# A change to a kernel

A Trainium2 kernel in Tile. Each change is traced through the code before it is run; then its result is given, and at the end why.

## The inputs

From the reference program:

~~~python
D_MODEL = 1024
BATCH = 1
SEQ = 1024
DEPTH = 1
DEC_BATCH = 8
DEC_SEQ = 8
PAST_LEN = 8192
PAGE_SIZE = 128
D_INNER = D_MODEL
HEAD_DIM = 64
N_HEADS = D_INNER // HEAD_DIM
N_GROUPS = 2
HEADS_PER_GROUP = N_HEADS // N_GROUPS
D_STATE = 128
CONV_WIDTH = 4
CONV_DIM = D_INNER + 2 * N_GROUPS * D_STATE
SSD_CHUNK = 128
D_POOL = D_MODEL // 2
POOL_WINDOWS = (2, 4, 8, 16)
N_POOL_GROUPS = len(POOL_WINDOWS)
POOL_GROUP = D_POOL // N_POOL_GROUPS
POOL_HIST = max(POOL_WINDOWS) - 1
N_BRANCHES = 2
EPS = 1e-6
IN_SPLITS = (D_INNER, CONV_DIM, N_HEADS, D_POOL, D_POOL, N_BRANCHES * D_MODEL)
D_IN_PROJ = sum(IN_SPLITS)
IN_OFFSETS = tuple(int(v) for v in np.cumsum(IN_SPLITS)[:-1])
kernel_name = 'hybrid_ssd_pool_gated_decoder_step'
F32 = jnp.float32
_first_inputs = setup_inputs
_narrow_inputs = setup_inputs
~~~

The reference program's inputs, by name, type and shape:

~~~text
x_prompt: float32 [1, 1024, 1024]
x_sample: float32 [8, 8, 1024]
state_conv: float32 [1, 8, 3, 1536]
state_ssm: float32 [1, 8, 16, 64, 128]
state_pool: float32 [1, 8, 15, 512]
norm_pre: float32 [1, 1024]
w_in: float32 [1, 1024, 5648]
conv_w: float32 [1, 4, 1536]
conv_b: float32 [1, 1536]
dt_bias: float32 [1, 16]
a_log: float32 [1, 16]
d_skip: float32 [1, 16]
ssm_norm: float32 [1, 1024]
w_branch_a: float32 [1, 1024, 1024]
pool_mix: float32 [1, 4, 128, 128]
pool_scale: float32 [1, 512]
w_branch_b: float32 [1, 512, 1024]
w_out: float32 [1, 1024, 1024]
norm_post: float32 [1, 1024]
~~~

## The kernel

This version passes the check below. Parts that the changes do not touch are left out, as marked.

~~~python
from collections import defaultdict
from contextlib import ExitStack
import concourse.bass as bass
import concourse.tile as tile
from concourse import mybir
from concourse._compat import with_exitstack
from concourse.masks import make_identity
F32 = mybir.dt.float32
F32R = mybir.dt.float32r
I32 = mybir.dt.int32
AF = mybir.ActivationFunctionType
ALU = mybir.AluOpType
# ... lines 13 to 23 left out
HIST = 15
# ... lines 25 to 30 left out
def hybrid_decoder_step(
    ctx: ExitStack,
    tc: tile.TileContext,
    x_prompt, x_sample, state_conv, state_ssm, state_pool, norm_pre, w_in, conv_w, conv_b,
    dt_bias, a_log, d_skip, ssm_norm, w_branch_a, pool_mix, pool_scale, w_branch_b, w_out, norm_post,
    yp, ys, conv_p, ssm_p, pool_p, conv_s, ssm_s, pool_s,
):
    nc = tc.nc
    ctx.enter_context(tc.manual_schedule())
    cst = ctx.enter_context(tc.tile_pool(name="cst", bufs=1))
    sm = ctx.enter_context(tc.tile_pool(name="sm", bufs=6))
    zp = ctx.enter_context(tc.tile_pool(name="zp", bufs=ZP))
    rp = ctx.enter_context(tc.tile_pool(name="rp", bufs=6))
    wp = ctx.enter_context(tc.tile_pool(name="wp", bufs=2))
    dp = ctx.enter_context(tc.tile_pool(name="dp", bufs=1, space=bass.MemoryType.DRAM))
    px = ctx.enter_context(tc.tile_pool(name="px", bufs=2, space=bass.MemoryType.PSUM))
    uid = [0]
    def nm(s):
        uid[0] += 1
        return f"{s}_{uid[0]}"
    big = [Slots(zp, "z", ZP)]
    owner = {}
    def zt(shape=(128, LT), dt=F32):
        for s in big:
            if s.free:
                s.free -= 1
                t = s.pool.tile(list(shape), dt, tag=s.tag, name=nm(s.tag))
                owner[id(t)] = (s, t)
                return t
        raise AssertionError("no slot is free")
    def zfree(*ts):
        for t in ts:
            owner.pop(id(t))[0].free += 1
    def rt(n=384):
        return rp.tile([128, 512], F32, tag="r", name=nm("r"))[:, 0:n]
    def mt(shape, dt=F32):
# ... lines 67 to 73 stand in the diff
    def split(hi, lo, src, eng=None):
        nc.scalar.copy(hi, src)
        (eng or nc.vector).tensor_tensor(lo, src, hi.bitcast(F32), op=ALU.subtract)
    def bc(ap, n):
        return ap.unsqueeze(len(ap.shape)).to_broadcast(list(ap.shape) + [n])
    main, pe, post = [], defaultdict(list), defaultdict(list)
    def at(slot, fn, *args, key=1):
        post[slot].append((key, len(post[slot]), fn, args))
    def at_pe(slot, fn, *args, first=False):
        pe[slot].insert(0 if first else len(pe[slot]), (fn, args))
    mtags = ["m0"]
    def psum_main():
        t = mtags.pop(0)
        mtags.append(t)
        return bank(t)
    class Slab:
        def __init__(self, src, col, kn):
            self.src, self.col, self.kn = src, col, kn
        def dma(self, raw=None):
            self.raw = wp.tile([128, 8, 128], F32, tag="raw", bufs=1, name=nm("raw")) if raw is None else raw
            nc.sync.dma_start(self.raw[:, 0:self.kn],
                              self.src.rearrange("(k p) e -> p k e", p=128)[:, 0:self.kn, self.col:self.col + 128])
        def conv(self, eng=None):
            self.hi = wp.tile([128, 8, 128], F32R, tag="whi", name=nm("whi"))
            self.lo = wp.tile([128, 8, 128], F32R, tag="wlo", name=nm("wlo"))
            n = self.kn
            split(self.hi[:, 0:n], self.lo[:, 0:n], self.raw[:, 0:n], eng)
        def w(self, k, p):
            return (self.lo if p == 2 else self.hi)[:, k]
    slabs = []
    def group3(slab, c, rhs):
        a, b = CHUNKS[c]
        box = {}
        def emit():
            ps = box["ps"] = psum_main()
            for k in range(slab.kn):
# ... lines 110 to 121 left out
    hp_ctx = tc.tile_pool(name="hp", bufs=1)
    hpool = hp_ctx.__enter__()
# ... lines 124 to 127 left out
    sb_ctx = tc.tile_pool(name="sb", bufs=1, side="right")
    sb = sb_ctx.__enter__()
    hst = sb.tile([128, 4, 256], F32, name="hst")
    es = sb.tile([128, 8, NS], F32, name="es")
    s0_ctx = tc.tile_pool(name="s0", bufs=1, side="right")
    s1 = s0_ctx.__enter__()
    cur = {}
    def stl(shape, tag, bufs):
        return cur["s"].tile(shape, F32, tag=tag, bufs=bufs, name=nm(tag))
# ... lines 137 to 141 left out
    def rsqrt(dst, ssq, n, scale):
        nc.gpsimd.tensor_scalar(dst, ssq, scale, EPS, op0=ALU.mult, op1=ALU.add)
# ... lines 144 to 151 left out
    hd = {}
    def N(t):
        n = 128 if t < 8 else NS
        sq, rs = tiny([128, 1]), tiny([128, 1])
        xn = s1.tile([128, D_MODEL], F32, tag="xn", bufs=4, name=nm("xn"))
        nc.scalar.activation(xn[0:n], xts[t][0:n], AF.Square, accum_out=sq[0:n])
        rsqrt(rs[0:n], sq[0:n], n, 1.0 / D_MODEL)
        hd[t] = (n, xts[t], rs, xn, slice(128 * t, 128 * t + n))
    def scale(t, eng, parts):
        n, xt, rs, xn, _ = hd[t]
# ... lines 162 to 166 left out
    def scale2(t):
        n, xt, rs, xn, _ = hd[t]
# ... lines 169 to 171 left out
    def head_T(t, hf):
        n, xn = hd[t][0], hd[t][3]
        ps = hd[t, hf] = bank(("xb", "pyo", "pst")[t % 3])
# ... lines 175 to 177 left out
    def head_E(t, hf):
        n, sl = hd[t][0], hd[t][4]
        src = hd[t, hf].rearrange("p (k n) -> p k n", k=4)[:, :, 0:n]
        split(Hhi[:, 4 * hf:4 * hf + 4, sl], Hlo[:, 4 * hf:4 * hf + 4, sl], src)
    steps = {"N": N, "S": lambda t: scale(t, nc.vector, 1), "D": lambda t: scale(t, nc.vector, 2),
             "G": lambda t: scale2(t),
             "T": lambda t: head_T(t, 0), "U": lambda t: head_T(t, 1), "E": lambda t: head_E(t, 0), "F": lambda t: head_E(t, 1)}
# ... lines 185 to 189 left out
    dsk = ct([128, 8], "dsk")
    ba = mt([128, 2, 16])
    bias_b, na = ba[:, 0], ba[:, 1]
    histc = [sm.tile([128, 6, 24], F32, tag="hist", bufs=2, name=nm("histc")) for _ in range(2)]
# ... lines 194 to 215 left out
    def hist_dma():
        for hf in range(2):
            hr = pbox["h", hf] = s1.tile([24, 768], F32, tag="xn", bufs=4, name=nm("xn"))
            nc.sync.dma_start(hr, state_conv[0].rearrange("b k c -> (b k) c")[:, 768 * hf:768 * hf + 768])
        for q in range(2):
            nc.sync.dma_start(dsk[64 * q:64 * q + 64],
                              d_skip[0].rearrange("(j q) -> q j", q=2)[q].partition_broadcast(64),
                              allow_slow_non_contiguous=True)
        nc.sync.dma_start(bias_b, dt_bias[0].partition_broadcast(128))
        nc.sync.dma_start(na, a_log[0].partition_broadcast(128))
    def params_T():
        ps = bank("pst")
        nc.tensor.transpose(ps[:, 0:72], pbox["p"], ident[0:72, 0:72])
        nc.vector.tensor_scalar(par[:, 0:60], ps[:, 0:60], 0.5, None, op0=ALU.mult)
        nc.vector.tensor_copy(par[:, 60:72], ps[:, 60:72])
    def hist_T():
        for hf in range(2):
            ps = bank("pst")
            for i in range(6):
                nc.tensor.transpose(ps[:, 24 * i:24 * i + 24], pbox["h", hf][:, 128 * i:128 * i + 128], ident[0:24, 0:24])
            nc.vector.tensor_copy(histc[hf], ps[:, 0:144].rearrange("p (i k) -> p i k", i=6))
        nc.scalar.activation(na, na, AF.Exp)
        nc.vector.tensor_scalar(na, na, -1.0, None, op0=ALU.mult)
    X, Bt, Ct = [None] * 8, [None] * 2, [None] * 2
    class Conv:
        def __init__(self, i):
            self.i, self.slab = i, Slab(w_in[0], C_X + 128 * i, 8)
            self.R, self.A = {}, {}
        def alloc(self):
            o = self.o = zt()
            i = self.i
            if i < 8:
                X[i] = o
            elif i < 10:
                Bt[i - 8] = o
            else:
                Ct[i - 10] = o
        def group(self, c):
# ... lines 254 to 260 stand in the diff
            i = self.i
            n = min(b, LP) - a
            w = n if c < 2 else n + 88
            ps = box["ps"]
            if c == 0:
                self.alloc()
            R = self.R[c] = rt(3 + w)
            if c == 0:
                nc.gpsimd.memset(R[:, 0:3], 0.0)
            else:
                m = CHUNKS[c - 1][1] - CHUNKS[c - 1][0]
                nc.gpsimd.tensor_copy(R[:, 0:3], self.R[c - 1][:, m:m + 3])
            nc.scalar.copy(R[:, 3:3 + n], ps[:, 0:n])
            if c == 2:
                Rs = R[:, 3 + n:].rearrange("p (b q) -> p b q", q=11)
                nc.gpsimd.tensor_copy(Rs[:, :, 0:3], histc[i // 6][:, i % 6].rearrange("p (b k) -> p b k", b=8))
# ... lines 277 to 283 stand in the diff
            w = A.shape[1]
            for k in range(1, 4):
                nc.vector.scalar_tensor_tensor(A, R[:, k:k + w], cw(k, i), A, op0=ALU.mult, op1=ALU.add)
        def fin(self, c):
            a, b = CHUNKS[c]
            n = min(b, LP) - a
            A = self.A[c]
            T = rt(A.shape[1])
            nc.scalar.activation(T, A, AF.Tanh)
            nc.vector.scalar_tensor_tensor(self.o[:, a:a + n], T[:, 0:n], 1.0, A[:, 0:n], op0=ALU.add, op1=ALU.mult)
            if c == 2:
                v = lambda t: bass.AP(t.tensor, t[:, n + 3:n + 4].offset, [list(t.ap[0]), [11, 8], [1, 8]])
                nc.vector.scalar_tensor_tensor(self.o[:, LP:LT].rearrange("p (b t) -> p b t", b=8), v(T), 1.0, v(A),
                                               op0=ALU.add, op1=ALU.mult)
    dtv = ct([128, 9, 16], "dtv")
    acm = ct([128, 9, 16], "acm")
    dte = ct([128, 9, 16], "dte")
    cdec = ct([128, 9, 16], "cdec")
    dscr = dp.tile([2, 128, 128], F32, name="dscr")
    dss = dp.tile([2, 16, NS], F32, name="dss")
    class DtStep:
        def load(self):
            self.w = s1.tile([128, 8, 32], F32, tag="dst", name="dst")
            nc.gpsimd.memset(self.w, 0.0)
            nc.sync.dma_start(self.w[:, :, 0:16], w_in[0].rearrange("(k p) e -> p k e", p=128)[:, :, C_DT:C_DT + 16])
        def sums(self, k):
            self.h[k] = zt()
            (nc.gpsimd if k % 2 else nc.vector).tensor_tensor(self.h[k], Hhi[:, k].bitcast(F32), Hlo[:, k].bitcast(F32), op=ALU.add)
        def group(self):
            box = {}
            self.h = [None] * 8
            def emit():
                for c, (a, b) in enumerate(CHUNKS):
                    ps = box[c] = bank(("m0", "pyo", "pyo")[c])
                    for k in range(8):
                        i = k % 4
                        nc.tensor.matmul(ps[32 * i:32 * i + 32, 0:b - a], self.w[:, k], self.h[k][:, a:b], start=k < 4,
                                         stop=k > 3, tile_position=(0, 32 * i))
                zfree(*self.h)
            main.append(emit)
            t = len(main) - 1
            for k in range(8):
                at(t - (4, 4, 3, 3, 3, 2, 2, 2)[k], self.sums, k, key=0.5)
            at(t + 1, self.evac, box, key=0)
            at_pe(t + 3, self.tok)
            at(t + 3, self.softplus)
            at_pe(t + 5, self.cums)
            at(t + 5, self.cums_post)
            at_pe(t + 6, self.rowsT)
            at(t + 6, self.rows_post, key=4)
            at(t + 7, self.store)
            at(t + 8, common_a, key=6)
            at(t + 9, common_b, key=6)
            at(t + 11, common_c, key=6)
        def evac(self, box):
            self.dtr = zt()
            self.tmp = zt((128, 5, 9, 16))
            nc.gpsimd.memset(self.tmp[64:128, 0, 8], 0.0)
# ... lines 342 to 348 stand in the diff
            zfree(self.dtr)
        def softplus(self):
            v, tt, u, e, r = (self.tmp[:, i] for i in range(5))
            self.adt = v
            for i, p in enumerate(self.pd):
                n, m = (128, 4) if i < 2 else (NS, 1)
                d = v[0:n, 4 * i:4 * i + m]
                nc.vector.tensor_reduce(d, p[0:n, 0:128 * m].rearrange("p (t i h) -> p t h i", t=m, i=4)[:, :, 0:16],
                                        axis=mybir.AxisListType.X, op=ALU.add)
                nc.vector.tensor_tensor(d, d, bias_b[0:n].unsqueeze(1).to_broadcast([n, m, 16]), op=ALU.add)
            nc.scalar.activation(tt, v, AF.Abs)
            nc.scalar.activation(tt, tt, AF.Exp, scale=-1.0)
            nc.vector.tensor_scalar(u, tt, 1.0, None, op0=ALU.add)
            nc.vector.tensor_scalar(e, u, 1.0, None, op0=ALU.subtract)
            nc.vector.tensor_tensor(e, tt, e, op=ALU.subtract)
            nc.vector.reciprocal(r, u)
            nc.vector.tensor_tensor(e, e, r, op=ALU.mult)
            nc.scalar.activation(u, u, AF.Ln)
            nc.vector.tensor_tensor(e, e, u, op=ALU.add)
            nc.vector.scalar_tensor_tensor(dtv, v, 0.0, e, op0=ALU.max, op1=ALU.add)
            nc.vector.tensor_tensor(v, dtv, na.unsqueeze(1).to_broadcast([128, 9, 16]), op=ALU.mult)
        def cums(self):
            ps = self.pc = bank("pst")
            nc.tensor.matmul(ps[:, 0:128], tri, self.adt[:, 0:8], start=True, stop=True)
            nc.tensor.matmul(ps[:, 128:144], btri, self.adt[:, 8], start=True, stop=True)
            nc.tensor.matmul(ps[:, 144:272], ones, self.adt[:, 0:8], start=True, stop=True)
            nc.tensor.matmul(ps[:, 272:288], bones, self.adt[:, 8], start=True, stop=True)
        def cums_post(self):
            ps = self.pc
            flat = lambda a: a.rearrange("p t h -> p (t h)")
            nc.vector.tensor_copy(flat(acm), ps[:, 0:144])
            nc.scalar.activation(flat(cdec), ps[:, 144:288], AF.Exp)
            nc.vector.tensor_tensor(flat(dte), ps[:, 144:288], flat(acm), op=ALU.subtract)
            nc.scalar.activation(dte, dte, AF.Exp)
        def rowsT(self):
            p = self.pr = bank("pst")
            nc.tensor.transpose(p[:, 0:128], acm[:, 0:8].rearrange("p t h -> p (t h)"), ident)
            nc.tensor.transpose(p[0:16, 128:192], acm[0:64, 8], ident[0:64, 0:64])
            zfree(self.tmp)
        def rows_post(self):
            self.r, p = zt((128, 2, 192)), self.pr
            for n, sl in ((128, slice(0, 128)), (16, slice(128, 192))):
                nc.vector.tensor_copy(self.r[0:n, 0, sl], p[0:n, sl])
                nc.scalar.activation(self.r[0:n, 1, sl], p[0:n, sl], AF.Exp)
        def store(self):
            for i in range(2):
                nc.sync.dma_start(dscr[i], self.r[:, i, 0:128])
                nc.sync.dma_start(dss[i], self.r[0:16, i, 128:192])
            zfree(self.r)
    BTs, CBs = {}, {}
    class Unit:
        def __init__(self, c, u):
            self.c, self.u, self.g = c, u, u // 2
            self.cols = slice(128 * c, 128 * c + 128)
            self.hd = slice(4 * u, 4 * u + 4)
            self.rows = slice(16 * c + 4 * u, 16 * c + 4 * u + 4)
        def place(self, t):
            at(t - 4, self.load_a, key=-5)
            at(t - 3, self.decay, key=9)
            at(t - 1, self.load_e, key=-13 if self.g else -4)
            at(t - 2, self.mask, key=1)
            if self.u % 2 == 0 and self.c == 0:
# ... lines 411 to 418 stand in the diff
            at_pe(t, self.mats)
            at(t, self.fade, key=-1)
            at(t, self.out, key=0.2)
            at(t, self.state, key=0.4)
            if self.c == 7:
                at_pe(t + 2, self.endT)
                at(t + 2, self.end)
        def bcT(self, c, p=None):
            p = self.pb = bank("xb") if p is None else p
            cols = slice(128 * c, 128 * c + 128)
            B, C = Bt[self.g][:, cols], Ct[self.g][:, cols]
            nc.tensor.transpose(p[:, 256:384], B, ident)
            nc.tensor.matmul(p[:, 384:512], B, C, start=True, stop=True)
        def bc_post(self, c):
            p = self.pb
            B = BTs[c, self.g] = mt([128, 2, 128], F32R)
            split(B[:, 0], B[:, 1], p[:, 256:384])
            CB = CBs[c, self.g] = stl([128, 128], "cb", 4)
            nc.vector.tensor_tensor(CB, p[:, 384:512], tri, op=ALU.mult)
        def load_a(self):
            if self.g and self.c % 5 > 2:
                q = 512 * (self.u % 2)
                self.A = smp["z"][self.c % 5 - 3][:, q:q + 512].rearrange("p (h l) -> p h l", h=4)
            else:
                self.A = stl([128, 4, 128], "sa", 5)
            nc.sync.dma_start(self.A, dscr[0, self.rows].partition_broadcast(128))
        def load_e(self):
            if self.c:
                self.E = stl([128, 2, 128], "se", 4)
                for q in range(2):
                    src = dscr[1, self.rows].rearrange("(i q) l -> q i l", q=2)[q]
                    nc.sync.dma_start(self.E[64 * q:64 * q + 64], src.partition_broadcast(64))
        def xT(self):
            p = self.px = bank("xb")
            for i in range(2):
                nc.tensor.transpose(p[:, 128 * i:128 * i + 128], X[2 * self.u + i][:, self.cols], ident)
            if self.u % 2 == 0 and self.c < 7:
                self.bcT(self.c + 1, p)
        def prep(self):
            v = lambda t: t.rearrange("p (a h q) -> p a h q", h=4, q=64)
            if self.g and self.c % 3 == 2:
                x0, xx = rt(256), rt(512)
            else:
# ... lines 462 to 471 stand in the diff
            A = self.A
            for h in range(4):
                hh = 4 * self.u + h
                nc.scalar.activation(A[:, h], A[:, h], AF.Relu, bias=acm[:, self.c, hh:hh + 1], scale=-1.0)
            nc.scalar.activation(A, A, AF.Exp, scale=-1.0)
        def mask(self):
            A = self.A
            nc.gpsimd.tensor_tensor(A, A, CBs[self.c, self.g].unsqueeze(1).to_broadcast([128, 4, 128]), op=ALU.mult)
        def mats(self):
            py = self.py = bank("pyo")
            x0, A = self.x0, self.A
            hs = hst[:, self.u]
            for i in range(2):
                for q in range(2):
                    nc.tensor.matmul(py[64 * q:64 * q + 64, 128 * i:128 * i + 128], x0[:, 2 * i + q], A[:, 2 * i + q], start=True, stop=True)
            if self.c:
                for i in range(2):
                    nc.tensor.matmul(py[:, 256 + 128 * i:384 + 128 * i], hs[:, 128 * i:128 * i + 128], Ct[self.g][:, self.cols], start=True, stop=True)
            self.ps = bank("pst")
            B = BTs[self.c, self.g]
            for i, (a, b) in enumerate(((0, 0), (0, 1), (1, 0))):
                nc.tensor.matmul(self.ps[:, 0:256], B[:, a], self.xx[:, b].rearrange("p h q -> p (h q)"), start=i == 0, stop=i == 2)
        def fade(self):
            if self.c:
                hv = hst[:, self.u].rearrange("p (h q) -> p h q", h=4)
                nc.gpsimd.tensor_tensor(hv, hv, bc(cdec[:, self.c, self.hd], 64), op=ALU.mult)
        def state(self):
            hs = hst[:, self.u]
            if self.c == 0:
                nc.vector.tensor_copy(hs, self.ps[:, 0:256])
            else:
                nc.vector.tensor_tensor(hs, hs, self.ps[:, 0:256], op=ALU.add)
        def out(self):
# ... lines 505 to 516 stand in the diff
            for i in range(2):
                nc.tensor.transpose(p[:, 128 * i:128 * i + 128], hst[:, self.u, 128 * i:128 * i + 128], ident)
        def end(self):
            so = mt([128, 2, 128])
            nc.vector.tensor_copy(so, self.pe[:, 0:256].rearrange("p (i n) -> p i n", i=2))
            u = self.u
            dst = ssm_p[0, 0].rearrange("h p n -> (h p) n")[256 * u:256 * u + 256].rearrange("(i r) n -> r i n", i=2)
            nc.sync.dma_start(dst, so)
    SC = slice(LP, LT)
    smp = {}
    zs = ct([128, 8, NS], "zs")
    def common_a():
        for q in range(2):
            src = dss[1].rearrange("(i q) l -> q i l", q=2)[q]
            nc.sync.dma_start(es[64 * q:64 * q + 64], src.partition_broadcast(64))
        M = smp["M"] = zt((64, 16, NS))
        nc.sync.dma_start(M, dss[0].partition_broadcast(64))
    def common_b():
        M = smp["M"]
        nc.vector.tensor_tensor(M, M, bc(acm[0:64, 8], NS), op=ALU.subtract)
        nc.vector.tensor_scalar(M, M, 0.0, None, op0=ALU.min)
    def common_c():
        nc.scalar.activation(smp["M"], smp["M"], AF.Exp)
    def common_pe(g):
        p = smp["p"] = bank("pst")
        nc.tensor.transpose(p[0:64, 0:128], Bt[g][:, SC], ident)
        nc.tensor.matmul(p[0:64, 128:192], Bt[g][:, SC], Ct[g][:, SC], start=True, stop=True)
    def common_post(g):
        p, M = smp["p"], smp["M"]
        bst = smp["B", g] = ct([64, 128], f"bst{g}")
        nc.scalar.copy(bst, p[0:64, 0:128])
        cm = mt([64, 64])
        nc.vector.tensor_tensor(cm, p[0:64, 128:192], btri[0:64, 0:64], op=ALU.mult)
        mg_ = M[:, 8 * g:8 * g + 8]
        nc.gpsimd.tensor_tensor(mg_, mg_, cm.unsqueeze(1).to_broadcast([64, 8, NS]), op=ALU.mult)
    def pad_c(g):
# ... lines 553 to 557 left out
    class Pair:
        def __init__(self, j):
            self.j, self.g = j, j // 4
        def place(self, t):
# ... lines 562 to 567 left out
            at_pe(t - 2, self.T)
            at(t - 2, self.prep, key=2)
            if self.j % 4 == 0:
# ... lines 571 to 573 left out
                at(t - 1, self.xsplit, key=0)
# ... lines 575 to 581 left out
        def bk(self):
# ... lines 583 to 585 left out
            for hf in range(2):
                r = slice(32 * hf, 32 * hf + 32)
                m = bc(bm[r, 4 * hf:4 * hf + 4], 128)
# ... lines 589 to 591 left out
        def T(self):
            self.pt = [bank("xb"), bank("xb")]
            for b in range(8):
                nc.tensor.transpose(self.pt[b // 4][:, 128 * (b % 4):128 * (b % 4) + 128], self.h0[:, b], ident)
        def xT(self):
            p = self.px = bank("pst")
            for i in range(4):
                nc.tensor.transpose(p[0:64, 128 * i:128 * i + 128], X[self.j + i][:, SC], ident)
        def xprep(self):
            x0 = smp["x0", self.g] = rt(512)[0:64]
            hh = slice(8 * self.g, 8 * self.g + 8)
            v = lambda a: a.rearrange("p (h q) -> p h q", h=8)
            nc.vector.tensor_tensor(v(x0), v(self.px[0:64]), bc(dtv[0:64, 8, hh], 64), op=ALU.mult)
        def xsplit(self):
            x0 = smp["x0", self.g]
            x1 = rt(512)[0:64]
# ... lines 608 to 610 left out
            nc.vector.tensor_tensor(v(x1), v(x0), bc(dte[0:64, 8, hh], 64), op=ALU.mult)
            for hf in range(2):
                r = slice(32 * hf, 32 * hf + 32)
                for i in range(2):
                    nc.scalar.copy(S[32 * i:32 * i + 32, hf], x1[r])
                nc.vector.tensor_tensor(S[64:96, hf], x1[r], S[r, hf].bitcast(F32), op=ALU.subtract)
        def prep(self):
# ... lines 618 to 624 left out
            nc.gpsimd.tensor_tensor(self.h0, self.h0, bc(dec, 128), op=ALU.mult)
        def mats(self):
            j, cs = self.j, smp["C", self.g]
            py = self.py = bank("pyo")
            for b in range(8):
                c = b % 4
                nc.tensor.matmul(py[32 * c:32 * c + 32, 0:128], cs[:, b], self.hT[:, b],
                                 start=b < 4, stop=b > 3, tile_position=(0, 32 * c))
            self.pn = [bank("pst"), bank("pst")]
            for hf in range(2):
                nc.tensor.matmul(self.pn[hf], smp["xs"][:, hf, 128 * (j % 4):128 * (j % 4) + 128],
                                 smp["K"][:, hf].rearrange("p b n -> p (b n)"), start=True, stop=True)
        def evac(self):
            self.y2 = mt([128, 128])
            nc.scalar.copy(self.y2, self.py[:, 0:128])
        def state(self):
            for hf in range(2):
                hv = self.h0[:, 4 * hf:4 * hf + 4].rearrange("p b n -> p (b n)")
                nc.vector.tensor_tensor(hv, hv, self.pn[hf], op=ALU.add)
        def fold(self):
            j, py = self.j, self.py
            for q in range(2):
                nc.tensor.matmul(py[64 * q:64 * q + 64, 128:192], smp["x0", self.g][:, 64 * (2 * (j % 4) + q):64 * (2 * (j % 4) + q) + 64],
                                 smp["M"][:, 2 * j + q], start=True, stop=True)
            nc.tensor.transpose(py[:, 0:128], self.y2, ident)
        def out(self):
            j, py = self.j, self.py
            tm = mt([128, NS])
            xv = X[j][:, SC]
            v = lambda t: t.rearrange("p (f c t) -> p f c t", f=2, c=4)
            nc.vector.tensor_tensor(v(tm), py[:, 0:128].rearrange("p (c f t) -> p f c t", c=4, t=8)[:, 0:2], v(es[:, j]), op=ALU.mult)
            nc.vector.tensor_tensor(tm, py[:, 128:192], tm, op=ALU.add)
            nc.vector.scalar_tensor_tensor(xv, xv, dsk[:, j:j + 1], tm, op0=ALU.mult, op1=ALU.add)
        def store(self):
            j = self.j
            nc.sync.dma_start(ssm_s[0, :, 2 * j:2 * j + 2].rearrange("b h p n -> (h p) b n"), self.h0)
    class ZTile:
        def __init__(self, j):
            self.j, self.slab = j, Slab(w_in[0], C_Z + 128 * j, 8)
        def group(self, c):
            t, box = group3(self.slab, c, hrhs)
            at(t + 1, self.gate, c, box, key=2)
            return t
        def gate(self, c, box):
            a, b = CHUNKS[c]
            n = min(b, LP) - a
# ... lines 671 to 679 stand in the diff
    class Norm:
        def __init__(self, g):
            self.g = g
        def place(self, sq, sm, rs, sc):
            for c in range(3):
                at(sq[c], self.squares, c, key=3)
                at_pe(sm[c], self.sums, c, first=self.g == 0 and c == 1)
                at(sm[c], self.collect, c, key=0)
            at(rs, self.rstd, key=1)
            for c in range(3):
                at(sc[c] - 1, self.diag, c, key=-6)
                at_pe(sc[c], self.spread, c)
                at(sc[c] + (self.g == 0 and c == 2), self.scale, c, key=3)
        def squares(self, c):
            a, b = CHUNKS[c]
            s = self.s = rt(b - a)
            nc.scalar.activation(s, X[4 * self.g][:, a:b], AF.Square)
            for i in range(1, 4):
                q = rt(b - a)
                nc.scalar.activation(q, X[4 * self.g + i][:, a:b], AF.Square)
                nc.vector.tensor_tensor(s, s, q, op=ALU.add)
            self.h = [rt(b - a).bitcast(F32R) for _ in range(2)]
            split(self.h[0], self.h[1], s)
        def sums(self, c):
            p = self.p = bank("pst" if self.g or c == 1 else "pyo")
            for i in range(2):
                nc.tensor.matmul(p[:, 0:CHUNKS[c][1] - CHUNKS[c][0]], ones_r, self.h[i], start=i == 0, stop=i == 1)
        def collect(self, c):
            if c == 0:
                self.rs = tiny([128, 9])
            t = CTILES[c]
            m = min(len(t), 3)
            d = rt(512).rearrange("p (t n) -> p t n", n=128)
            nc.vector.tensor_tensor(d[:, 0:m], self.p[:, 0:128 * m].rearrange("p (t n) -> p t n", n=128),
                                    ident.unsqueeze(1).to_broadcast([128, m, 128]), op=ALU.mult)
            nc.vector.tensor_reduce(self.rs[:, t[0]:t[0] + m], d[:, 0:m], axis=mybir.AxisListType.X, op=ALU.add)
            if c == 2:
                nc.vector.tensor_tensor(d[:, 3, 0:64], self.p[:, 384:448], ident[:, 0:64], op=ALU.mult)
                nc.vector.tensor_reduce(self.rs[:, 8:9], d[:, 3, 0:64], axis=mybir.AxisListType.X, op=ALU.add)
# ... lines 719 to 723 left out
        def diag(self, c):
            t = CTILES[c]
            n = CHUNKS[c][1] - CHUNKS[c][0]
            self.d = [rt(n).bitcast(F32R) for _ in range(2)]
            m = min(len(t), 3)
            for i, eng in enumerate((nc.vector, nc.gpsimd)):
                v = self.rh[:, 9 * i + t[0]:9 * i + t[0] + m].bitcast(F32)
                eng.tensor_tensor(self.d[i][:, 0:128 * m].rearrange("p (t n) -> p t n", t=m),
                                  ident.unsqueeze(1).to_broadcast([128, m, 128]), bc(v, 128), op=ALU.mult)
                if c == 2:
                    eng.tensor_tensor(self.d[i][:, 384:448], ident[:, 0:64], bc(self.rh[:, 9 * i + 8].bitcast(F32), 64), op=ALU.mult)
        def spread(self, c):
            p = self.pb = bank("xb")
# ... lines 737 to 739 left out
        def scale(self, c):
# ... lines 741 to 743 left out
            for j in list(g4) + [None]:
                if j is not None:
                    if c == 0:
                        yhl[j] = (zt(dt=F32R), zt(dt=F32R))
                    v[j] = rt(b - a)
# ... lines 749 to 757 left out
    def branch_a0(m):
        slab = Slab(w_branch_a[0, 0:512], 128 * m, 4)
        def fin(c, box):
# ... lines 761 to 763 left out
            nc.vector.tensor_copy(mg[m][:, a:b], box["ps"][:, 0:b - a])
        for c in range(3):
            t, box = group3(slab, c, yrhs(0))
            at(t + 1, fin, c, box, key=-1)
    sgs = {}
    def gate_a(m):
        slab = Slab(w_in[0], C_GA + 128 * m, 8)
        def fin(c, box):
# ... lines 772 to 774 left out
            s = sgs[m, c] = rt(b - a) if m else sgs["z"][:, a:b]
            nc.scalar.activation(s, box["ps"][:, 0:b - a], AF.Sigmoid)
        for c in range(3):
            t, box = group3(slab, c, hrhs)
            at(t + 1, fin, c, box, key=2)
        return t
    def branch_a1(m):
        slab = Slab(w_branch_a[0, 512:1024], 128 * m, 4)
        def fin(c, box):
            a, b = CHUNKS[c]
            v = mg[m][:, a:b]
            nc.vector.tensor_tensor(v, box["ps"][:, 0:b - a], v, op=ALU.add)
# ... lines 787 to 789 left out
        for c in range(3):
            t, box = group3(slab, c, yrhs(4))
            at(t + 1, fin, c, box, key=2)
# ... lines 793 to 805 left out
    def pool_T():
        p = bank("pst")
        for k in range(4):
            nc.tensor.transpose(p[:, 120 * k:120 * k + 120], pool["r"][:, 128 * k:128 * k + 128], ident[0:120, 0:120])
        for k in range(0, 4, 2):
            h = sm.tile([128, 2, 120], F32, tag="hist", bufs=2, name=nm("histp"))
# ... lines 812 to 815 left out
    class Pool:
# ... lines 817 to 837 left out
        def windows(self, c, box):
# ... lines 839 to 844 left out
            U = rt(HIST + n)
# ... lines 846 to 859 left out
            while s < w:
                e = 2 * s - 1
                T = rt(HIST + n)
                nc.vector.tensor_tensor(T[:, e:], S[:, e:], S[:, e - s:HIST + n - s], op=ALU.add)
                S = T
# ... lines 865 to 873 left out
            if c == 2:
                S, s = Us, 1
                while s < w:
                    e = 2 * s - 1
                    T = mt([128, 8, 23])
                    nc.vector.tensor_tensor(T[:, :, e:], S[:, :, e:], S[:, :, e - s:23 - s], op=ALU.add)
                    S = T
# ... lines 881 to 885 left out
        def stT(self):
            p = self.p = bank("pst")
# ... lines 888 to 933 left out
    def gate_b(m, prev=None):
        slab = Slab(w_in[0], C_GB + 128 * m, 8)
        def fin(c, box):
# ... lines 937 to 940 left out
        for c in range(3):
# ... lines 942 to 944 left out
            at(t + 1, fin, c, box, key=2)
        return t
    mhl = [None] * 8
    def branch_b(m):
        slab = Slab(w_branch_b[0], 128 * m, 4)
        def fin(c, box):
            a, b = CHUNKS[c]
            v, s = mg[m][:, a:b], sgb[m][:, a:b]
            nc.vector.tensor_tensor(s, box["ps"][:, 0:b - a], s, op=ALU.mult)
            nc.vector.tensor_tensor(v, v, s, op=ALU.add)
            if c == 2:
                zfree(sgb[m])
        for c in range(3):
            t, box = group3(slab, c, lambda k, p: yb[k][1 if p == 1 else 0])
            at(t + 1, fin, c, box, key=2)
# ... lines 960 to 974 left out
    def H(i):
        nc.tensor.matmul(bank("m0")[:, 0:128], ident, ident, start=True, stop=True)
    def R(e):
        nb = bank("m0")
        nc.tensor.matmul(nb, ones[0:1], nrow[:, 512 * e:512 * e + 512], start=True, stop=True)
        nc.vector.tensor_copy(npre[:, 512 * e:512 * e + 512], nb)
    steps.update({"H": H, "R": R, "W": lambda i: cv[i].slab.conv(nc.gpsimd), "V": lambda i: cv[i].slab.conv(nc.vector),
                  "P": lambda i: params_T(), "K": lambda i: consts()})
    plan = ("R0 N0 R1 H0 N1 D0 H0 T0 U0 S1 N2 H0 S2 T1 N3 U2 T2 F0 W0 S3 E0 U1 E1 H0 T3 H0 U3 N4 F1 D4 W1 | "
            "T4 E2 E3 F2 N5 E4 N6 S5 P0 S6 F3 U4 F4 | "
            "U5 T5 | "
            "T6 N7 F5 K0 U6 D7 T7 E5 | "
            "N8 S8 T8 U7 E7 U8 E6 E8 F6 F8 F7")
    for slot, part in enumerate(plan.split("|")):
        for w in part.split():
            fn, n = steps[w[0]], int(w[1])
            if slot:
                at_pe(slot, fn, n)
            else:
                fn(n)
    for c in range(3):
        for i in range(2):
            cv[i].group(c)
    at_pe(5, hist_T)
    at(1, zfree, raw1, key=9)
    at(0, cv[8].slab.dma, key=5)
    dts = DtStep()
    at(3, dts.load, key=5)
    at(2, hist_dma, key=5)
    at(5, zfree, npre, key=9)
    for i in (8, 10, 2, 3):
        for c in range(3):
            cv[i].group(c)
        if i == 8:
            dts.group()
    p2 = len(main)
    for i in (9, 11, 4, 5, 6, 7):
        for c in range(3):
            cv[i].group(c)
# ... lines 1014 to 1022 stand in the diff
            smp["z"] = [zt(), zt()]
        else:
            smp["z"] += [zt(), zt(dt=F32R)]
# ... lines 1026 to 1031 stand in the diff
        for c in range(3):
            zts[j].group(c)
    for c in range(8):
        for q in range(2):
            Unit(c, 2 + q).place(p3 + 3 + c + q)
    def open_s():
        s0_ctx.__exit__(None, None, None)
        cur["c"] = tc.tile_pool(name="s1", bufs=1, side="right")
        cur["s"] = cur["c"].__enter__()
    at(9, open_s, key=9)
    def swap_s():
        cur["c"].__exit__(None, None, None)
        smp["ctx"] = tc.tile_pool(name="s2", bufs=1, side="right")
        cur["s"] = smp["ctx"].__enter__()
        reuse(1)
    at(p3 + 11, swap_s, key=0.8)
    p4 = len(main)
    for j in range(4, 8):
        for c in range(3):
            zts[j].group(c)
    def gate_s(j):
        xv = X[j][:, SC]
        nc.vector.scalar_tensor_tensor(xv, xv, 0.5, zs[:, j], op0=ALU.mult, op1=ALU.mult)
    for j in range(8):
        pr = Pair(j)
        pr.tx = p3 + 13 + j // 4
        t = p3 + 15 + j + j // 4
        pr.place(t)
        at(max(t + 1, p3 + 3 * j + 3), gate_s, j, key=8)
    def end_s():
        smp["ctx"].__exit__(None, None, None)
        sb_ctx.__exit__(None, None, None)
        zfree(smp["M"], *smp["z"])
        zq = ctx.enter_context(tc.tile_pool(name="zq", bufs=ZQ, side="right"))
        big.append(Slots(zq, "q", ZQ))
    at(p3 + 24, end_s, key=2)
    Norm(0).place((p3 + 15, p3 + 17, p3 + 20), (p3 + 17, p3 + 19, p3 + 22), p3 + 22, (p3 + 24, p3 + 25, p3 + 26))
# ... lines 1069 to 1072 left out
    at(p5, tags, "m0", "pyo", key=9)
# ... lines 1074 to 1088 left out
    def conv_state(hf):
        p0, p1 = bank("xb"), bank("xb")
# ... lines 1091 to 1128 left out
    def open_t():
        hp_ctx.__exit__(None, None, None)
        tp = tbox["p"] = ctx.enter_context(tc.tile_pool(name="tp", bufs=1))
# ... lines 1132 to 1135 left out
    def wo_dma(k):
        wraw[k] = [rt(512), rt(512)]
# ... lines 1138 to 1143 left out
    at(p8, open_t, key=0)
    for k in range(2):
        at(p8, wo_dma, k, key=4)
# ... lines 1147 to 1157 left out
        at(p9, msplit, m, key=9)
# ... lines 1159 to 1162 left out
    at(p9, npost_dma, key=10)
    class Out:
# ... lines 1165 to 1179 left out
                    nc.tensor.matmul(box["ps"][:, 0:b - a], lh, rh[k][:, a:b], start=k == 0 and i == 0,
                                     stop=k == 7 and rh is Wlo)
        def tail(self, t, e, box):
            at(t + 1, self.half, e, box, key=1)
            if e == len(self.parts) - 1:
                at(t + 1, self.fin, key=2)
# ... lines 1186 to 1196 left out
        def half(self, e, box):
# ... lines 1198 to 1201 left out
            if self.t == 8:
                v = rt(b - a)
                nc.scalar.copy(v[0:n], box["ps"][64:64 + n, 0:b - a])
                nc.vector.tensor_tensor(v[0:n], v[0:n], ps, op=ALU.add)
                ps = v[0:n]
            sq = self.sq[0:n]
            nc.scalar.activation(self.o[0:n, a:b], ps, AF.Square, scale=1.0 / 32, accum_out=sq[:, e:e + 1])
            nc.vector.tensor_tensor(self.o[0:n, a:b], ps, npost["t"][0:n, a:b], op=ALU.mult)
            if e == 0:
                nc.gpsimd.tensor_scalar(sq[:, 0:1], sq[:, 0:1], EPS, None, op0=ALU.add)
            elif e == 1 and len(self.parts) == 3:
                nc.gpsimd.tensor_tensor(sq[:, 0:1], sq[:, 0:1], sq[:, 1:2], op=ALU.add)
        def fin(self):
            n, e = self.n, len(self.parts) - 1
            rs, sq = self.rs[0:n], self.sq[0:n]
            nc.gpsimd.tensor_tensor(rs, sq[:, 0:1], sq[:, e:e + 1], op=ALU.add)
            nc.gpsimd.tensor_tensor(rs, rs, half[0:n, 0:1], op=ALU.pow)
            cut = ((0, 512, 0), (512, 1024, 0)) if e == 1 else ((0, 256, 1), (256, 640, 0), (640, 1024, 0))
            for a, b, w in cut:
                o, x = self.o[0:n, a:b], self.x[0:n, a:b]
                if w:
                    nc.scalar.activation(o, o, AF.Copy, scale=rs)
                    nc.gpsimd.tensor_tensor(o, o, x, op=ALU.add)
                else:
                    nc.vector.scalar_tensor_tensor(o, o, rs, x, op0=ALU.mult, op1=ALU.add)
                (nc.scalar if w else nc.sync).dma_start(outs[self.t][:, a:b], o)
            zfree(self.x, self.o)
    ot = [Out(t) for t in range(9)]
    boxes = [(o, e, {}) for o in ot[:2] for e in range(2)]
    for ks in (range(3), range(3, 8)):
        main.append(lambda ks=ks: [o.mats(e, box, ks) for o, e, box in boxes])
    for o, e, box in boxes:
        if e == 0:
            at(p9 + 1, o.load, key=5)
        o.tail(p9 + 1, e, box)
    at(p9 - 1, tags, "m0", "pyo", "xb", "pst", key=9)
    for t in (2, 8, 3, 4, 5, 6, 7):
        ot[t].place()
    sl = slabs
    for n in range(2, len(sl)):
        tp_, prev = sl[n - 1]
        t_conv = tp_ if n > 2 else 4
# ... lines 1244 to 1249 stand in the diff
        if t < len(main):
            main[t]()
        for _, _, fn, args in sorted(post[t], key=lambda x: x[:2]):
            fn(*args)
_INS = ['x_prompt', 'x_sample', 'state_conv', 'state_ssm', 'state_pool', 'norm_pre', 'w_in', 'conv_w', 'conv_b',
        'dt_bias', 'a_log', 'd_skip', 'ssm_norm', 'w_branch_a', 'pool_mix', 'pool_scale', 'w_branch_b', 'w_out', 'norm_post']
_OUTS = [((1, 1024, 1024), 'float32'), ((8, 8, 1024), 'float32'), ((1, 1, 3, 1536), 'float32'),
         ((1, 1, 16, 64, 128), 'float32'), ((1, 1, 15, 512), 'float32'), ((1, 8, 3, 1536), 'float32'),
         ((1, 8, 16, 64, 128), 'float32'), ((1, 8, 15, 512), 'float32')]
def kernel(**inputs):
    import numpy as _np
    import concourse.bacc as _bacc
    import concourse.tile as _tile
    from concourse import mybir as _mybir
    from concourse.bass_utils import run_bass_kernel_spmd as _run
    nc = _bacc.Bacc("TRN2", target_bir_lowering=False, num_devices=1)
    arrays, args = {}, []
    for name in _INS:
        a = _np.ascontiguousarray(inputs[name])
        arrays[f"in_{name}_dram"] = a
        args.append(nc.dram_tensor(f"in_{name}_dram", a.shape, _mybir.dt.from_np(a.dtype), kind="ExternalInput").ap())
    for i, (shape, dtype) in enumerate(_OUTS):
        dt = _mybir.dt.from_np(_np.dtype(dtype))
        args.append(nc.dram_tensor(f"out_{i}_dram", shape, dt, kind="ExternalOutput").ap())
    with _tile.TileContext(nc) as tc:
        hybrid_decoder_step(tc, *args)
    r = _run(nc, [arrays], core_ids=[0])
    return tuple(r.results[0][f"out_{i}_dram"] for i in range(len(_OUTS)))
~~~

## The check

Each version is built for the chip and then run in the instruction-level simulator with its race detector on. The run must end, and the outputs must be finite and agree with the reference within bounds. A version can fail by a data race, a semaphore race, a deadlock, NaN or inf, wrong values, a read of memory that it has not written, or a refusal by the build. The simulator fills memory that was never written with NaN and refuses most reads of bytes that still belong to an earlier tile. Tile gives a tile its slot at its first write; tiles of one tag take their slots in the order in which the code first writes them, while other ready work may be reordered; a deadlock over slots is found when the kernel is built.

## Change 1, to the kernel above

~~~diff
--- before.py
+++ after.py
@@ -67,7 +67,16 @@
         return sm.tile(shape, dt, tag="m", name=nm("m"))
     def ct(shape, name, dt=F32):
         return cst.tile(shape, dt, name=name)
+    qx = {}
+    def deal(**bufs):
+        if qx:
+            qx["ctx"].__exit__(None, None, None)
+        qx["ctx"] = tc.tile_pool(name=nm("qx"), bufs=1, space=bass.MemoryType.PSUM)
+        qx["pool"], qx["bufs"] = qx["ctx"].__enter__(), bufs
+    deal(xb=2, pst=2)
     def bank(tag):
+        if tag in qx["bufs"]:
+            return qx["pool"].tile([128, 512], F32, tag=tag, bufs=qx["bufs"][tag], name=nm(tag))
         return px.tile([128, 512], F32, tag=tag, name=nm(tag))
     def tiny(shape):
         return sm.tile(shape, F32, tag="t", name=nm("t"))
@@ -254,7 +263,7 @@
             t, box = group3(self.slab, c, hrhs)
             at(t + 1, self.evac, c, box, key=0)
             at(t + 2, self.taps, c, key=5)
-            at(t + 3, self.fin, c, key=1)
+            at(t + 3, self.fin, c, key=-0.5)
             return t
         def evac(self, c, box):
             a, b = CHUNKS[c]
@@ -277,7 +286,7 @@
                 nc.scalar.copy(Rs[:, :, 3:11], ps[:, n:n + NS].rearrange("p (b t) -> p b t", b=8))
                 nc.gpsimd.tensor_copy(coll[:, i, 0:3], R[:, n:n + 3])
                 nc.gpsimd.tensor_copy(coll[:, i, 3:27].rearrange("p (b k) -> p b k", b=8), Rs[:, :, 8:11])
-            A = self.A[c] = rt(w)
+            A = self.A[c] = bank("cva")[:, 0:w] if "cva" in qx["bufs"] and (self.i, c) != (7, 2) else rt(w)
             nc.scalar.activation(A, R[:, 0:w], AF.Identity, bias=cb(i), scale=cw(0, i))
         def taps(self, c):
             i, R, A = self.i, self.R[c], self.A[c]
@@ -342,7 +351,7 @@
             for c, (a, b) in enumerate(CHUNKS):
                 nc.scalar.copy(self.dtr[:, a:b], box[c][:, 0:b - a])
         def tok(self):
-            self.pd = [bank("pst"), bank("pst"), bank("pyo")]
+            self.pd = [bank("pst"), bank("xb"), bank("pyo")]
             for t in range(9):
                 n = 128 if t < 8 else NS
                 nc.tensor.transpose(self.pd[t // 4][0:n, 128 * (t % 4):128 * (t % 4) + 128], self.dtr[:, 128 * t:128 * t + n], ident)
@@ -411,8 +420,7 @@
                 at_pe(t - 4 - (self.g == 0), self.bcT, 0)
                 at(t - 4, self.bc_post, 0, key=0 if self.g else 3)
             at_pe(t - 2, self.xT, first=self.g == 1)
-            at(t - 2, self.xprod, key=1.5)
-            at(t - 1, self.xsplit, key=0 if self.g else -8)
+            at(t - 2, self.xsplit, key=-0.9 if self.g else 0.1)
             at(t - 2, self.prep, key=-1 if self.g else 0)
             if self.u % 2 == 0 and self.c < 7:
                 at(t - 2, self.bc_post, self.c + 1, key=-2.4 if self.g else 0.6)
@@ -462,10 +470,9 @@
                 x0, xx = stl([128, 256], "sx", 4), stl([128, 512], "sy", 4)
             x0, self.xx = v(x0)[:, 0], v(xx.bitcast(F32R))
             self.x0 = x0
-            nc.vector.tensor_tensor(x0, self.px[:, 0:256].rearrange("p (h q) -> p h q", h=4), bc(dtv[:, self.c, self.hd], 64), op=ALU.mult)
-        def xprod(self):
-            self.x1 = rt(256).rearrange("p (h q) -> p h q", h=4)
-            nc.gpsimd.tensor_tensor(self.x1, self.x0, bc(dte[:, self.c, self.hd], 64), op=ALU.mult)
+            x = self.x1 = self.px[:, 0:256].rearrange("p (h q) -> p h q", h=4)
+            nc.vector.tensor_tensor(x0, x, bc(dtv[:, self.c, self.hd], 64), op=ALU.mult)
+            nc.vector.tensor_tensor(x, x0, bc(dte[:, self.c, self.hd], 64), op=ALU.mult)
         def xsplit(self):
             split(self.xx[:, 0], self.xx[:, 1], self.x1)
         def decay(self):
@@ -505,12 +512,13 @@
             py = self.py
             if self.c:
                 E = self.E
+                y = py[:, 0:256].rearrange("p (i l) -> p i l", i=2)
                 nc.vector.tensor_tensor(E, py[:, 256:512].rearrange("p (i l) -> p i l", i=2), E, op=ALU.mult)
-                nc.vector.tensor_tensor(E, py[:, 0:256].rearrange("p (i l) -> p i l", i=2), E, op=ALU.add)
+                nc.vector.tensor_tensor(y, y, E, op=ALU.add)
             for i in range(2):
                 j = 2 * self.u + i
                 xv = X[j][:, self.cols]
-                nc.vector.scalar_tensor_tensor(xv, xv, dsk[:, j:j + 1], self.E[:, i] if self.c else py[:, 128 * i:128 * i + 128],
+                nc.vector.scalar_tensor_tensor(xv, xv, dsk[:, j:j + 1], py[:, 128 * i:128 * i + 128],
                                                op0=ALU.mult, op1=ALU.add)
         def endT(self):
             p = self.pe = bank("pst")
@@ -671,9 +679,9 @@
             ps = box["ps"]
             T = rt(b - a)
             nc.scalar.activation(T, ps[:, 0:b - a], AF.Tanh, scale=0.5)
-            nc.vector.scalar_tensor_tensor(T[:, 0:n], T[:, 0:n], 1.0, ps[:, 0:n], op0=ALU.add, op1=ALU.mult)
+            nc.vector.scalar_tensor_tensor(ps[:, 0:n], T[:, 0:n], 1.0, ps[:, 0:n], op0=ALU.add, op1=ALU.mult)
             xv = X[self.j][:, a:a + n]
-            nc.vector.scalar_tensor_tensor(xv, xv, 0.5, T[:, 0:n], op0=ALU.mult, op1=ALU.mult)
+            nc.vector.scalar_tensor_tensor(xv, xv, 0.5, ps[:, 0:n], op0=ALU.mult, op1=ALU.mult)
             if c == 2:
                 nc.vector.scalar_tensor_tensor(zs[:, self.j], T[:, n:n + NS], 1.0, ps[:, n:n + NS], op0=ALU.add, op1=ALU.mult)
     yhl = {}
@@ -1014,9 +1022,9 @@
     for n in range(16):
         Unit(n // 2, n % 2).place(p2 + 3 + n)
     at_pe(20, common_pe, 0, first=True)
-    at(20, common_post, 0, key=6)
+    at(20, common_post, 0, key=-3)
     at_pe(p2 + 10, common_pe, 1, first=True)
-    at(p2 + 10, common_post, 1, key=6)
+    at(p2 + 10, common_post, 1, key=-3)
     def reuse(g):
         zfree(Bt[g], Ct[g])
         if g == 0:
@@ -1026,6 +1034,8 @@
     at(p2 + 19, pad_c, 0, key=8)
     at(p2 + 19, reuse, 0, key=9)
     p3 = len(main)
+    post[5].insert(0, (-99, -1, lambda: deal(xb=1, pst=1, cva=2), ()))
+    at(p3 + 1, lambda: deal(xb=2, pst=2), key=90)
     at(p3 + 4, pad_c, 1, key=8)
     zts = [ZTile(j) for j in range(8)]
     for j in range(4):
@@ -1244,6 +1254,7 @@
         at(t_conv, sl[n][1].conv, nc.vector if sl[n][0] >= p5 else nc.gpsimd, key=3)
         if n + 1 < len(sl):
             at(t_conv, sl[n + 1][1].dma, key=4)
+    ctx.callback(lambda: qx["ctx"].__exit__(None, None, None))
     for t in range(len(main) + 2):
         for fn, args in pe[t]:
             fn(*args)
~~~

### Trace

1. The hunks in order.
 - `deal` and `bank`: tags xb and pst leave px for a re-dealt PSUM pool qx, which starts as xb=2, pst=2.
 - Conv `fin` key goes from 1 to -0.5.
 - Conv `A` comes from tag "cva" while that tag is dealt, except for (7, 2).
 - `tok`: the middle tile moves from pst to xb.
 - Unit.place: `xprod` is gone, and `xsplit` moves from t-1 to t-2.
 - `prep`: x1 is now the PSUM tile px, rewritten in place.
 - Unit `out`: y accumulates in py.
 - ZTile `gate`: the product is stored in ps.
 - `common_post` keys for g=0 (slot 20) and g=1 (slot p2+10) go from 6 to -3.
 - Re-deals: front of post[5] to xb=1, pst=1, cva=2; at p3+1 with key 90 back to xb=2, pst=2.
 - A callback closes the last qx pool.

2. Slot numbers. The first loop over `for c in range(3): for i in range(2)` gives main 0..5. cv[8] takes 6..8. `if i == 8: dts.group()` appends main[9], so t=9 in DtStep.group. cv[10], cv[2] and cv[3] take 10..18, so p2=19. Six more convs give p3=37. The body of `group3` is partly left out, but its callers take one slot per call, and `at_pe(5, hist_T)` after six groups agrees with that count.

3. Bank total. px holds m0 and pyo at 2 each, which is 4 banks. qx holds 2+2, then 1+1+2, then 2+2, always 4. That makes 8 banks of 2 KiB, exactly the PSUM per partition. `deal` exits the old pool before entering the new one, so the sum holds.

4. Does the first re-deal close a pool with unread tiles? The head plan ends in slot 4 (`E6 E8 F6 F8 F7`). hist_T in pe[5] copies both of its pst tiles inside itself. The lambda has key -99 in post[5], after pe[5]. Nothing is left in xb or pst. The sort key is `x[:2]`, so the sort never compares functions.

5. cva with two slots. For a conv at main s, A is written at s+1 (key 0), tapped at s+2 and last read at s+3 (key -0.5).
 - First: main 4 evacuates in slot 5, after the deal. Main 3's A came from `rt` in slot 4 and stays there.
 - Middle, slot 12: the convs around main 9 leave a gap. In slot 15, fin of main 12 (-0.5) precedes evac of main 14 (0), leaving only 13 and 14 live.
 - Last: (7, 1) is main 35, evacuated at 36 and finished at 38 with key -0.5, before key 90. (7, 2) uses `rt`.
 Two slots suffice. Widths fit: c=2 has n=384 and w=472, below 512.

6. Operands of cva. ACT writes fp32 into PSUM. The taps read R from SBUF and A from PSUM, and `fin` reads T from SBUF and A from PSUM. That is one PSUM tensor input each, within the limit the Trainium skill states for VectorE in its PSUM page. GpSimd touches no A. Closed.

7. xb with one slot.
 - tok is in slot 12, read by softplus in 12.
 - bcT(0) for g=0 is at 22-4-1=17, read at 18.
 - xT runs in 20..35, one per slot. Its readers are bc_post (0.6), prep (0) and xsplit (0.1), all in the same slot.
 - For g=1, bcT is in 36, read in 36. xT in 38 is read at -2.4, -1 and -0.9, before key 90.
 No slot needs two. In `prep`, x0 is taken from x before x is overwritten, and x1 = x0*dte as before; dte dates from slot 14. The write covers columns 0:256, while bc_post reads 256:512.

8. pst with one slot. tok's first tile is in 12, cums is in 14, rowsT in 15, common_pe(0) in 20, mats in 22..37, endT in 38. Slot 29 holds two: common_pe(1) first, then mats of the unit at 29. The mats matmul into pst must wait for common_post(1)'s ACT copy and DVE multiply. With key -3 these precede `out` (0.2) and `state` (0.4), which wait on mats. Earlier ACT and DVE work depends only on PE work up to slot 28. The queues therefore form no cycle, which is what the moved key achieves.

9. Does moving the key change order against anything else common_post touches? It ends with `nc.gpsimd.tensor_tensor(mg_, mg_, cm...)` on `M = smp["M"]`. M's other writers are placed by `at(t + 8, common_a, key=6)`, `at(t + 9, common_b, key=6)` and `at(t + 11, common_c, key=6)`. With t=9 these are slots 17, 18 and 20. For g=1 the multiply is in slot 29, after all three.

10. For g=0 it shares slot 20 with common_c. Before the change both had key 6. common_c was registered earlier, inside dts.group, so its len index was smaller and `nc.scalar.activation(smp["M"], smp["M"], AF.Exp)` ran first: M = exp(d)*cm. Now (-3, ...) sorts before (6, ...). The multiply is traced first and the Exp afterwards, over all of M. Tile honours this traced order with semaphores, so there is no race. Heads 0..7 hold exp(d*cm) instead of exp(d)*cm.

11. Consequence. Where btri makes cm zero, the entry becomes exp(0)=1 instead of 0. Non-causal and cross-sequence tokens get weight 1. `fold` in Pair j=0..3 multiplies x0 by `smp["M"][:, 2 * j + q]`, and `out` adds the result to X[j][:, SC]. That feeds the gate, the norm and ys. No later printed line rewrites heads 0..7 of M before those folds. Overflow would need d*cm above about 88; d is clipped to at most 0, but cm can be negative. The input values are not printed, so inf is possible but less likely than finite error.

12. Remaining places. `out`: y and py are one PSUM input with E in SBUF, and the final multiply-add reads xv in SBUF and py. `gate`: T[:, n:n+NS] and ps[:, n:n+NS] are untouched by the in-place write to 0:n, so zs is unchanged. Tile orders the same-bank accesses. At p3+1, endT of the unit at 36 is in slot 38 and its `end` (key 1) precedes key 90. The unit at 37 uses the new pool in 39.

13. Weighing. The slot and bank arithmetic closes, including the double pst use in slot 29. The certain fault is the reversed order of common_c and common_post(0) in slot 20, present on every schedule. The forecast is a run that ends, with sample outputs that are finite but wrong; inf is the lesser alternative.

Verdict before the run: it gives wrong values (chance of passing: 4 in 100).

### Result

The version produced NaN or inf.

~~~text
NonfiniteError: dt.float32@z_163_1021_set+640:[[1088, 128], [1, 448]]_acted has 128 nonfinite elements, 0.2232142857142857%
~~~

## Trying a fix

Steps 10 and 11 found this. The 448 columns from 640 are chunk 2 of a `z` tile, likely an `X` tile read by `Norm.squares`. The 128 nonfinite elements fit one sample column over all partitions. `common_post(0)` must again follow `common_c`; slot 20 needs no early key.

~~~diff
--- before.py
+++ after.py
@@ -1023,5 +1023,5 @@
         Unit(n // 2, n % 2).place(p2 + 3 + n)
     at_pe(20, common_pe, 0, first=True)
-    at(20, common_post, 0, key=-3)
+    at(20, common_post, 0, key=6)
     at_pe(p2 + 10, common_pe, 1, first=True)
     at(p2 + 10, common_post, 1, key=-3)
~~~

At equal key 6 `common_c` has the smaller index, so the Exp precedes the mask product and heads 0 to 7 of M are bounded by cm again. The single pst bank is next wanted by mats in slot 22, traced after both readers of slot 20. Slot 29 keeps its early key. Left risks are the changed order of tag m tiles in slot 20 and a fault hidden behind the inf; both look small. Chance of passing: 88 in 100.

The patched version passed the check.

The pass confirms that the restored key cures the fault: the Exp again comes first. It does not show which instruction met the non-finite values; that reading stays likely, and the patched version was not run on a chip. The patch gives up the early key in slot 20 alone and adds no further order. The key -3 in slot 29 stays, and no run tested that hunk alone. No printed line shows another such swap.

## Why change 1 failed

The rule that decides comes from the code: `sorted(post[t], key=lambda x: x[:2])` orders a slot by key and, on a tie, by the order of registration. `dts.group()` registers `common_c` before `at(20, common_post, 0, ...)`, so the equal keys of 6 protected the Exp before the change. A chip would be harmed too, because the traced dataflow itself computes the wrong expression; which outputs it would give is not shown.

The trace in hindsight. Steps 9 to 11 reached the cause, including the tie at key 6. The error is the ranking in steps 11 and 13. Step 11 said "Overflow would need d*cm above about 88" and stopped at the Exp itself. It did not follow `X` into `nc.scalar.activation(s, X[4 * self.g][:, a:b], AF.Square)` and its loop, where squaring roughly halves the exponent needed, to about 44 for factors near one.

It also ranked inf as less likely with no bound on `cm`, although `common_pe` forms each entry as a sum of 128 products of `Bt` and `Ct` values, with no printed bound or sign. The input values are not printed, so the code made inf a strong candidate without proving it. With one slot per `group3` call, which step 2 infers because part of that body is left out, the slot counts recount correctly: p2=19, p3=37, and 29 for `common_post(1)`.

To carry over. When a sort key moves a step, compare it with every step it crosses in that slot that writes a tile it touches or reads a tile it writes, tie-breaks included. If the swap puts a signed factor inside an Exp, follow the result through later Square steps before choosing between wrong values and inf.
